# A change to a kernel

A Trainium2 kernel in Tile. Each change is traced through the code before it is run; then its result is given, and at the end why.

## The inputs

From the reference program:

~~~python
D_MODEL = 1024
BATCH = 1
SEQ = 1024
DEPTH = 1
D_MIX = 1024
POOL_WINDOWS = (2, 4, 8, 16)
POOL_WIDTH = 512
POOL_GROUP = POOL_WIDTH // len(POOL_WINDOWS)
N_HEADS = 8
N_KV_HEADS = 2
HEAD_DIM = 64
ATTN_WIDTH = N_HEADS * HEAD_DIM
KV_WIDTH = N_KV_HEADS * HEAD_DIM
N_IDX_HEADS = 8
IDX_DIM = 64
TOPK_MAX = 256
ROPE_THETA = 10000.0
Q_BLOCK = 128
EPS = 1e-6
SPLITS = (POOL_WIDTH, POOL_WIDTH, ATTN_WIDTH, KV_WIDTH, KV_WIDTH, ATTN_WIDTH,
          N_IDX_HEADS * IDX_DIM, IDX_DIM, N_IDX_HEADS)
D_IN_PROJ = 2888
kernel_name = "hybrid_pool_dsa_parallel_heads"
_drawn_inputs = setup_inputs
def setup_inputs(seed: int = 0) -> dict:
    key = jax.random.key(seed)
    ks = jax.random.split(key, 12)
    f32 = jnp.float32
    x = jax.random.normal(ks[0], (BATCH, SEQ, D_MODEL), f32)
    c = jax.random.normal(ks[1], (BATCH, D_MODEL), f32)
    norm_w = 1.0 + 0.1 * jax.random.normal(ks[2], (DEPTH, D_MODEL), f32)
    w_ada = jax.random.normal(ks[3], (DEPTH, D_MODEL, 3 * D_MODEL), f32) * D_MODEL ** -0.5
    b_ada = 0.01 * jax.random.normal(ks[4], (DEPTH, 3 * D_MODEL), f32)
    w_in = jax.random.normal(ks[5], (DEPTH, D_MODEL, D_IN_PROJ), f32) * D_MODEL ** -0.5
    q_norm_w = 1.0 + 0.1 * jax.random.normal(ks[6], (DEPTH, HEAD_DIM), f32)
    k_norm_w = 1.0 + 0.1 * jax.random.normal(ks[7], (DEPTH, HEAD_DIM), f32)
    w_pool = jax.random.normal(ks[8], (DEPTH, len(POOL_WINDOWS), POOL_GROUP, POOL_GROUP), f32) * POOL_GROUP ** -0.5
    pool_scale = 1.0 + 0.1 * jax.random.normal(ks[9], (DEPTH, POOL_WIDTH), f32)
    w_out = jax.random.normal(ks[10], (DEPTH, D_MIX, D_MODEL), f32) * D_MIX ** -0.5
    return {"x": x, "c": c, "norm_w": norm_w, "w_ada": w_ada, "b_ada": b_ada,
            "w_in": w_in, "q_norm_w": q_norm_w, "k_norm_w": k_norm_w,
            "w_pool": w_pool, "pool_scale": pool_scale, "w_out": w_out}
def setup_inputs(seed=0):
    import zlib
    import numpy as np
    out = dict(_drawn_inputs(seed))
    spreads = {}
    factors = {'b_ada': 5.547, 'q_norm_w': 8.0, 'k_norm_w': 8.0}
    for name, (base, spread) in spreads.items():
        noise = np.random.default_rng([zlib.crc32(name.encode()), seed]).standard_normal(out[name].shape)
        drawn = base * np.exp(spread * noise) if base else spread * noise
        out[name] = __import__('jax').numpy.asarray(drawn.astype(out[name].dtype))
    for name, factor in factors.items():
        out[name] = (out[name] * factor).astype(out[name].dtype)
    return out
~~~

## The kernel

This version passes the check below.

~~~python
from contextlib import ExitStack
import concourse.bass as bass
import concourse.tile as tile
from concourse import mybir
from concourse._compat import with_exitstack
F32 = mybir.dt.float32
F32R = mybir.dt.float32r
BF16 = mybir.dt.bfloat16
U16 = mybir.dt.uint16
I32 = mybir.dt.int32
AF = mybir.ActivationFunctionType
OP = mybir.AluOpType
AX = mybir.AxisListType
PSUM = bass.MemoryType.PSUM
P = 128
S = 1024
NT = 8
NH = 8
TOPK = 256
EPS = 1e-6
NEG = -3.0e38
MASK_NEG = -1.0e30
KVW = 328
NBIG = 35
WBUF = 4
KEYS = 33 * P
WORDER = [0, 9, 10, 11, 12, 13, 14, 15, 16, 1, 2, 3, 4, 5, 6, 7, 8]
SEL_RATE = 0.85
PV_LAG = 2
LEAD_S = 2
LEAD_E = 1
KEY_RATE = 0.6
POOLED_RATE = 0.7
ATTENDED_RATE = 0.25
SWAP16 = [(i + 16) % 32 for i in range(32)]
@with_exitstack
def hybrid_layer(ctx, tc, xT, cT, nwT, badaT, wada, wq3, wet, wkv, qnw, knw, wpool,
                 pscale, wout, cosT, sinT, cosS, sinS, wcnt, ident_in, rowk, outT):
    nc = tc.nc
    V, A, G, PE = nc.vector, nc.scalar, nc.gpsimd, nc.tensor
    ctx.enter_context(tc.manual_schedule())
    cp = ctx.enter_context(tc.tile_pool(name="const", bufs=1))
    sp = ctx.enter_context(tc.tile_pool(name="small", bufs=2))
    rp = ctx.enter_context(tc.tile_pool(name="ring", bufs=2))
    bp = ctx.enter_context(tc.tile_pool(name="big", bufs=NBIG))
    dp = ctx.enter_context(tc.tile_pool(name="spill", bufs=1, space=bass.MemoryType.DRAM))
    p1 = ctx.enter_context(tc.tile_pool(name="ps1", bufs=4, space=PSUM))
    p2 = ctx.enter_context(tc.tile_pool(name="ps2", bufs=2, space=PSUM))
    cnt = [0]
    def nm(s):
        cnt[0] += 1
        return f"{s}_{cnt[0]}"
    def big(dt=F32, w=1024, s="b"):
        return bp.tile([P, w], dt, tag="b", name=nm(s))
    def ring(tag, shape, dt, bufs, pool=None):
        return (pool or rp).tile(shape, dt, tag=tag, name=nm(tag), bufs=bufs)
    def load(src, w=1024):
        t = ring("ld", [P, w], F32, 2)
        nc.sync.dma_start(t, src)
        return t
    def stage(w=512, parts=P):
        return ring("st", [parts, w], F32, 3)
    def small(s, w, dt=F32, bufs=2):
        return sp.tile([P, w], dt, tag=s, name=nm(s), bufs=bufs)
    def bank(w=512):
        return p1.tile([P, w], F32, tag="m", name=nm("m"))
    def pair():
        return p2.tile([P, 1024], F32, tag="s", name=nm("s"))
    def const(shape, dt, src=None, s="c"):
        t = cp.tile(shape, dt, name=nm(s))
        if src is not None:
            nc.sync.dma_start(t, src)
        return t
    def mm(out, lhsT, rhs, start, stop):
        PE.matmul(out, lhsT, rhs, start=start, stop=stop)
    def split_pool(src, hi, lo):
        G.tensor_scalar(hi, src, 1.0, 1.0, op0=OP.mult, op1=OP.mult)
        G.tensor_tensor(lo, src, hi.bitcast(F32), op=OP.subtract)
    def split_act(src, hi, lo):
        A.copy(hi, src)
        V.tensor_tensor(lo, src, hi.bitcast(F32), op=OP.subtract)
    class Streams:
        def __init__(self):
            self.items = []
        def add(self, gen, rate=1.0):
            self.items.append([gen, rate, 0.0])
        def tick(self):
            for it in list(self.items):
                it[2] += it[1]
                while it[2] >= 1.0:
                    it[2] -= 1.0
                    if next(it[0], self) is self:
                        self.items.remove(it)
                        break
        def drain(self):
            while self.items:
                for it in self.items:
                    it[2] = 1.0 - it[1]
                self.tick()
    side = Streams()
    def run(main):
        for _ in main:
            settle()
            side.tick()
    late = []
    def settle():
        while late:
            late.pop(0)()
    def seq(*gens):
        for g in gens:
            yield from g
    def once(fn, *args):
        fn(*args)
        yield
    c_sb = const([P, 8], F32, cT)
    xt = []
    for j in range(NT):
        t = big(s="xt")
        nc.sync.dma_start(t, xT[j])
        xt.append(t)
        if j == 0:
            ident = const([P, P], F32, ident_in)
    nw_sb = const([P, 8], F32, nwT)
    bada_sb = const([P, 24], F32, badaT)
    ones = const([P, 1], F32)
    G.memset(ones, 1.0)
    eps_sb = const([P, 1], F32)
    G.memset(eps_sb, EPS)
    blk = const([P, 2], F32)
    G.memset(blk, 0.0)
    G.memset(blk[0:64, 0:1], 1.0)
    G.memset(blk[64:128, 1:2], 1.0)
    masks = {}
    for i in range(2):
        n = (i + 1) * P
        m = cp.tile([P, n], BF16, name=nm("mask"))
        G.memset(m, 0.0)
        G.affine_select(m[:, i * P:n], m[:, i * P:n], pattern=[[-1, P]], base=0, channel_multiplier=1,
                        compare_op=OP.is_ge, fill=MASK_NEG)
        masks[i] = m
    keys = const([P, KEYS], U16)
    def key(i):
        o = sum((q + 1) * P for q in range(2, i))
        return keys[:, o:o + (i + 1) * P]
    mod_sb = const([P, 24], F32)
    gs = const([P, 8], F32)
    scb = big(s="scb")
    rsb = big(s="rsb")
    def modulation(w, col):
        m = mod_sb[:, col:col + 1]
        V.scalar_tensor_tensor(w, w, 1.0, scb, op0=OP.mult, op1=OP.mult, accum_out=m)
        V.tensor_tensor(m, m, bada_sb[:, col:col + 1], op=OP.add)
    hhi, hlo = [], []
    whl, ada, q3 = {}, {}, {}
    def lead_loads(j):
        ada[j] = []
        for q in range(2):
            t = big(s="wa")
            nc.sync.dma_start(t, wada[2 * j + q])
            ada[j].append(t)
        if j % 2 == 0:
            q3[j // 2] = load(wq3[j // 2], 768)
    def lead_split(j):
        w = q3[j // 2][:, j % 2 * 384:(j % 2 + 1) * 384]
        whl[j] = (ring("wh", [P, 384], F32R, WBUF), ring("wl", [P, 384], F32R, WBUF))
        split_pool(w, *whl[j])
    def lead_mod(j):
        modulation(ada[j][0], 8 + j)
        V.scalar_tensor_tensor(gs[:, j:j + 1], mod_sb[:, 8 + j:9 + j], 1.0, nw_sb[:, j:j + 1],
                               op0=OP.add, op1=OP.mult)
        modulation(ada[j][1], j)
    def lead_hi(j, ps=None):
        xn = big(s="xn")
        hhi.append(big(F32R, s="hhi"))
        for c in ([slice(0, 512), slice(512, 1024)] if j == 0 else [slice(0, 1024)]):
            if ps is not None:
                V.tensor_tensor(xn[:, c], xt[j][:, c], ps[:, c], op=OP.mult)
            else:
                G.tensor_tensor(xn[:, c], xt[j][:, c], rsb[:, c], op=OP.mult)
            A.activation(xn[:, c], xn[:, c], AF.Identity, scale=gs[:, j:j + 1], bias=mod_sb[:, j:j + 1])
            A.copy(hhi[j][:, c], xn[:, c])
        return xn
    def lead_lo(j, xn):
        hlo.append(big(F32R, s="hlo"))
        V.tensor_tensor(hlo[j], xn, hhi[j].bitcast(F32), op=OP.subtract)
    acc3 = [pair(), pair()]
    acc3c = [bank(), bank()]
    def qcol(e, half):
        if e < 2:
            return acc3[e][:, half * 512:(half + 1) * 512]
        return acc3c[half]
    sc = const([P, 8], F32)
    A.activation(sc, c_sb, AF.Silu)
    warm = const([P, 1], F32)
    A.activation(warm, eps_sb, AF.Sqrt)
    ps_c = [bank(), bank()]
    for b in range(NT):
        PE.transpose(ps_c[b // 4][:, b % 4 * P:(b % 4 + 1) * P], sc[:, b:b + 1].to_broadcast([P, P]), ident)
    for b in range(2):
        V.tensor_copy(scb[:, b * 512:(b + 1) * 512], ps_c[b])
    acc = None
    for j in range(NT):
        sq = big(s="sq")
        A.activation(sq, xt[j], AF.Square)
        if acc is not None:
            V.tensor_tensor(acc, acc, sq, op=OP.add)
        else:
            acc = sq
    for j in range(3):
        lead_loads(j)
    lead_split(0)
    ps_r = bank(8)
    for b in range(NT):
        mm(ps_r[:, b:b + 1], acc[:, b * P:(b + 1) * P], ones, True, True)
    rs = const([P, 8], F32)
    lead_mod(0)
    A.activation(rs, ps_r, AF.Sqrt, scale=1.0 / 1024.0, bias=eps_sb)
    V.reciprocal(rs, rs)
    ps_b = pair()
    for b in range(NT):
        PE.transpose(ps_b[:, b * P:(b + 1) * P], rs[:, b:b + 1].to_broadcast([P, P]), ident)
    xn = lead_hi(0, ps_b)
    A.copy(rsb, ps_b)
    lead_split(1)
    lead_mod(1)
    wk, wkq = [], []
    def load_wk(t):
        n = len(range(3 * t, min(3 * t + 3, NT))) * KVW
        wkq.append((load(wkv[:, 3 * t * KVW:3 * t * KVW + n], n), n))
    def split_wk(t):
        w, n = wkq[t]
        hi, lo = big(F32R, n, "wkh"), big(F32R, n, "wkl")
        split_act(w, hi, lo)
        for q in range(n // KVW):
            wk.append((hi[:, q * KVW:(q + 1) * KVW], lo[:, q * KVW:(q + 1) * KVW]))
    for j in range(NT):
        nxt = None
        lead_lo(j, xn)
        if j + 1 < NT:
            nxt = lead_hi(j + 1)
        if j + 2 < NT:
            lead_split(j + 2)
            lead_mod(j + 2)
        if j + 3 < NT:
            lead_loads(j + 3)
        if 4 <= j < 7:
            load_wk(j - 4)
        if j >= 5:
            split_wk(j - 5)
        whi, wlo = whl[j]
        steps = [(whi, hhi[j], k, h) for k in range(1) for h in range(2)]
        order = [(k, h) for k in range(3) for h in range(2)]
        if j == 0:
            order = [(0, 0), (1, 0), (0, 1), (1, 1), (2, 0), (2, 1)]
        for k, half in order:
            wt, ht = ((whi, hhi[j]), (wlo, hhi[j]), (whi, hlo[j]))[k]
            for e in range(3):
                mm(qcol(e, half), wt[:, e * P:(e + 1) * P], ht[:, half * 512:(half + 1) * 512],
                   j == 0 and k == 0, j == NT - 1 and k == 2)
        xn = nxt
    tabs = {}
    for n, src in (("cos", cosT), ("sin", sinT)):
        tabs[n] = big(s=n)
        nc.sync.dma_start(tabs[n], src)
    cosS_sb = const([P, 8, 64], F32, cosS)
    sinS_sb = const([P, 8, 64], F32, sinS)
    rowk_sb = const([P, 18], F32, rowk)
    qnw_sb = const([P, 1], F32, qnw)
    knw_sb = const([P, 64], F32, knw)
    psc_sb = const([P, 4], F32, pscale)
    wcnt_sb = const([P, 4, 16], F32, wcnt)
    wp_sb = const([P, 4, P], F32, wpool)
    wt_load, wt_split = {}, {}
    def need_load(n):
        if n < 17 and n not in wt_load:
            wt_load[n] = load(wet[WORDER[n]])
    def need_split(c):
        n, kh = c // 2, c % 2
        if n < 17 and c not in wt_split:
            need_load(n)
            wt_split[c] = (ring("wh", [P, 512], F32R, WBUF), ring("wl", [P, 512], F32R, WBUF))
            split_pool(wt_load[n][:, kh * 512:(kh + 1) * 512], *wt_split[c])
    def etile(n, out_cb, grain=4):
        ps = [bank(), bank()]
        for kh in range(2):
            need_split(2 * n + kh)
            need_split(2 * n + kh + 1)
            need_load(n + 1)
            for half in range(2):
                if half == 1:
                    need_split(2 * n + kh + 2)
                for jj in range(4):
                    j = 4 * kh + jj
                    whi, wlo = wt_split[2 * n + kh]
                    for k, (wt, ht) in enumerate(((whi, hhi[j]), (wlo, hhi[j]), (whi, hlo[j]))):
                        mm(ps[half], wt[:, jj * P:(jj + 1) * P], ht[:, half * 512:(half + 1) * 512],
                           j == 0 and k == 0, j == NT - 1 and k == 2)
                    if (jj + 1) % grain == 0:
                        if kh == 1 and jj == 3:
                            late.append(lambda half=half: out_cb(half, ps[half]))
                        yield
    def rotate(x, n0):
        xs = x[:, n0:]
        n = S - n0
        cos_sb, sin_sb = tabs["cos"][:, n0:], tabs["sin"][:, n0:]
        sw = big(w=n, s="sw")
        V.stream_shuffle(sw, xs, SWAP16)
        yield
        G.tensor_tensor(xs, xs, cos_sb, op=OP.mult)
        G.tensor_tensor(sw, sw, sin_sb, op=OP.mult)
        yield
        V.tensor_tensor(xs, xs, sw, op=OP.add)
    def stack(x, ta, tb):
        A.copy(ta[0:64], x[0:64])
        A.copy(tb[64:128], x[64:128])
        V.tensor_tensor(ta[64:128], x[0:64], ta[0:64].bitcast(F32), op=OP.subtract)
        V.tensor_tensor(tb[0:64], x[64:128], tb[64:128].bitcast(F32), op=OP.subtract)
    def rope_rows(src, out):
        t2 = stage().rearrange("p (s d) -> p s d", s=8)
        s5 = src.rearrange("p s (a h i) -> p s a h i", a=2, h=2)
        t5 = t2.rearrange("p s (a h i) -> p s a h i", a=2, h=2)
        c5 = sinS_sb.rearrange("p s (a h i) -> p s a h i", a=2, h=2)
        for h in range(2):
            for aa in range(2):
                V.tensor_tensor(t5[:, :, aa, h, :], s5[:, :, aa, 1 - h, :], c5[:, :, aa, h, :], op=OP.mult)
        V.tensor_tensor(src, src, cosS_sb, op=OP.mult)
        for d in range(2):
            V.tensor_tensor(out[:, :, d, :], src, t2, op=OP.add)
    def dup_transpose(rows, hi, lo):
        ps = pair()
        for st in range(NT):
            PE.transpose(ps[:, st * P:(st + 1) * P], rows[:, st, :], ident)
        yield
        split_act(ps, hi, lo)
    vrow = big(s="vrow")
    krow = big(s="krow")
    kirow = stage()
    wi = const([P, 8, 8], F32)
    def key_value_rows():
        for st in range(NT):
            ps = bank(KVW)
            for j in range(NT):
                hi, lo = wk[j]
                for k, (ht, wt) in enumerate(((hhi[j], hi), (hlo[j], hi), (hhi[j], lo))):
                    mm(ps, ht[:, st * P:(st + 1) * P], wt, j == 0 and k == 0, j == NT - 1 and k == 2)
            def cb(st=st, ps=ps):
                A.copy(krow[:, st * P:(st + 1) * P], ps[:, 0:128])
                A.copy(vrow[:, st * P:(st + 1) * P], ps[:, 128:256])
                A.copy(kirow[:, st * 64:(st + 1) * 64], ps[:, 256:320])
                A.mul(wi[:, st, :], ps[:, 320:328], 0.125 * 8 ** -0.5)
            late.append(cb)
            if st >= 5:
                need_load(0)
            if st == 6:
                need_split(0)
            yield
    qi = []
    def index_queries(x):
        yield from rotate(x, 256)
        yield
        ta, tb = big(F32R, S - 256, "qi"), big(F32R, S - 256, "qi")
        stack(x[:, 256:], ta, tb)
        qi.extend((ta, tb))
        yield
    qi_x = []
    for e in range(3):
        x = big(s="qix")
        if e < 2:
            A.copy(x, acc3[e])
        else:
            for half in range(2):
                A.copy(x[:, half * 512:(half + 1) * 512], qcol(e, half))
        qi_x.append(x)
    def gate_mods():
        for b in range(NT):
            modulation(load(wada[16 + b]), 16 + b)
            yield
    side.add(seq(*[index_queries(x) for x in qi_x]), 1.4)
    side.add(gate_mods(), 1.0)
    run(key_value_rows())
    settle()
    x3 = big(s="qix")
    ki_hi, ki_lo = big(F32R, s="kih"), big(F32R, s="kil")
    kid = ring("kt", [P, S], F32, 2).rearrange("p (s t d) -> p s t d", s=8, t=2)
    side.add(once(rope_rows, kirow.rearrange("p (s d) -> p s d", s=8), kid))
    run(etile(0, lambda half, ps: A.copy(x3[:, half * 512:(half + 1) * 512], ps)))
    side.drain()
    side.add(seq(dup_transpose(kid.rearrange("p s t d -> p s (t d)"), ki_hi, ki_lo), index_queries(x3)))
    ga_d = dp.tile([P, 4, S], F32, name="ga_d")
    mixp_d = dp.tile([P, 4, S], F32, name="mixp_d")
    def gates(e, grain=4):
        def cb(half, ps):
            t = stage()
            A.activation(t, ps, AF.Silu)
            late.append(lambda: nc.sync.dma_start(ga_d[:, e, half * 512:(half + 1) * 512], t))
        return etile(1 + e, cb, grain)
    run(gates(0))
    side.drain()
    score = {}
    s23 = big(w=896, s="score")
    score[2], score[3] = s23[:, 0:384], s23[:, 384:896]
    for i in range(4, NT):
        score[i] = big(w=(i + 1) * P, s="score")
    def index_scores():
        for i in (7, 6, 5, 4, 3, 2):
            n = (i + 1) * P
            for h in range(NH):
                ps = pair()
                qh = qi[h][:, i * P - 256:(i + 1) * P - 256]
                for c0 in range(0, n, 512):
                    c1 = min(n, c0 + 512)
                    mm(ps[:, c0:c1], qh, ki_hi[:, c0:c1], True, False)
                    mm(ps[:, c0:c1], qh, ki_lo[:, c0:c1], False, True)
                r = ring("kt", [P, S], F32, 2)
                A.activation(r[:, :n], ps[:, :n], AF.Relu)
                if h == 0:
                    V.tensor_scalar(score[i], r[:, :n], wi[:, i, 0:1], None, op0=OP.mult)
                else:
                    V.scalar_tensor_tensor(score[i], r[:, :n], wi[:, i, h:h + 1], score[i],
                                           op0=OP.mult, op1=OP.add)
                yield
            d = score[i][:, i * P:n]
            G.affine_select(d, d, pattern=[[-1, P]], base=0, channel_multiplier=1,
                            compare_op=OP.is_ge, fill=NEG)
    side.add(seq(gates(1, 1), gates(2, 1)), 2.0 / 3)
    run(index_scores())
    side.drain()
    tiles = list(range(2, NT))
    on_act = (6, 7)
    nt = len(tiles)
    def selection():
        W = [(i + 1) * P for i in tiles]
        c0, neg, sgn, kc = (small(s, nt, bufs=1) for s in ("c0", "neg", "sgn", "kc"))
        for q, i in enumerate(tiles):
            A.activation(ring("junk", [P, W[q]], BF16, 2), score[i], AF.Sign,
                         accum_out=c0[:, q:q + 1])
        yield
        V.tensor_tensor(neg, c0, rowk_sb[:, 0:nt], op=OP.is_lt)
        V.tensor_scalar(sgn, neg, -2.0, 1.0, op0=OP.mult, op1=OP.add)
        V.tensor_tensor(kc, neg, rowk_sb[:, nt:2 * nt], op=OP.mult)
        V.tensor_tensor(kc, kc, rowk_sb[:, 2 * nt:3 * nt], op=OP.add)
        def magnitude(q, i):
            m = ring("kt", [P, W[q]], F32, 2)
            A.activation(m, score[i], AF.Relu, scale=sgn[:, q:q + 1])
            return m.bitcast(U16)
        for q, i in enumerate(tiles):
            m = magnitude(q, i)
            V.tensor_copy(key(i), m[:, 1::2])
            yield
        def bisect(nbits, out):
            a0 = tiles.index(on_act[0])
            x = small("x", nt)
            V.memset(x[:, 0:a0], float(1 << (nbits - 1)))
            V.memset(x[:, a0:nt], float(1 << (nbits - 1)) - 0.5)
            for b in range(nbits - 1, -1, -1):
                c = small("c", nt)
                for q, i in enumerate(tiles):
                    if i in on_act:
                        A.activation(ring("ajunk", [P, W[q]], BF16, 1), key(i), AF.Sign,
                                     bias=x[:, q:q + 1], scale=-1.0, accum_out=c[:, q:q + 1])
                    else:
                        V.tensor_scalar(ring("junk", [P, W[q]], BF16, 2), key(i), x[:, q:q + 1], None,
                                        op0=OP.is_lt, op1=OP.add, accum_out=c[:, q:q + 1])
                yield
                a, y = small("a", nt), small("y", nt)
                if b:
                    V.tensor_scalar(y, x, -float(1 << (b - 1)), None, op0=OP.add)
                    x = small("x", nt)
                else:
                    V.tensor_scalar(y[:, 0:a0], x[:, 0:a0], -1.0, None, op0=OP.add)
                    V.tensor_scalar(y[:, a0:nt], x[:, a0:nt], -0.5, None, op0=OP.add)
                    x = out
                V.tensor_tensor(a, c, kc, op=OP.is_le)
                V.scalar_tensor_tensor(x, a, float(1 << b), y, op0=OP.mult, op1=OP.add)
        th, tl = small("th", nt, bufs=1), small("tl", nt, bufs=1)
        yield from bisect(15, th)
        for q, i in enumerate(tiles):
            m = magnitude(q, i)
            w, k2 = ring("selw", [P, W[q]], U16, 2), ring("selw", [P, W[q]], U16, 2)
            V.tensor_scalar(w, key(i), th[:, q:q + 1], 65535.0, op0=OP.is_gt, op1=OP.mult)
            V.scalar_tensor_tensor(k2, key(i), th[:, q:q + 1], m[:, 0::2], op0=OP.is_equal, op1=OP.mult)
            V.tensor_tensor(key(i), k2, w, op=OP.max)
            yield
        yield from bisect(16, tl)
        ti, tj = small("ti", nt, I32, 1), small("tj", nt, I32, 1)
        V.tensor_copy(ti, th)
        V.tensor_copy(tj, tl)
        V.tensor_scalar(ti, ti, 16, None, op0=OP.logical_shift_left)
        V.tensor_tensor(ti, ti, tj, op=OP.bitwise_or)
        nth = small("nth", nt, bufs=1)
        V.scalar_tensor_tensor(nth, ti.bitcast(F32), -1.0, sgn, op0=OP.mult, op1=OP.mult)
        sg = {}
        cg = small("cg", nt, bufs=1)
        def signs(q, i):
            sg[i] = ring("junk", [P, W[q]], BF16, 2)
            A.activation(sg[i], score[i], AF.Sign, bias=nth[:, q:q + 1], scale=1.0, accum_out=cg[:, q:q + 1])
        signs(0, tiles[0])
        for q, i in enumerate(tiles):
            if q + 1 < nt:
                signs(q + 1, tiles[q + 1])
            eq, cum = ring("selw", [P, W[q]], BF16, 2), ring("selw", [P, W[q]], U16, 2)
            V.tensor_scalar(eq, sg[i], 0.0, None, op0=OP.is_equal)
            V.tensor_tensor_scan(cum, eq, eq, 0.0, op0=OP.add, op1=OP.max)
            need = small("need", 1)
            V.tensor_scalar(need, cum[:, W[q] - 1:W[q]], cg[:, q:q + 1], 0.5, op0=OP.subtract, op1=OP.mult)
            V.tensor_scalar(need, need, float(TOPK - W[q] // 2), None, op0=OP.add)
            mk = key(i).bitcast(BF16)
            V.scalar_tensor_tensor(eq, cum, need, sg[i], op0=OP.is_le, op1=OP.add)
            V.tensor_scalar(mk, eq, 1.0, MASK_NEG, op0=OP.is_lt, op1=OP.mult)
            masks[i] = mk
            yield
    kT = []
    def attention_keys():
        ksq = big(s="ksq")
        kss = const([P, 16], F32)
        A.activation(ksq, krow, AF.Square)
        V.tensor_reduce(kss, ksq.rearrange("p (a d) -> p a d", d=64), axis=AX.X, op=OP.add)
        yield
        A.activation(kss, kss, AF.Sqrt, scale=1.0 / 64.0, bias=eps_sb)
        V.reciprocal(kss, kss)
        kn = krow.rearrange("p (a d) -> p a d", d=64)
        V.tensor_tensor(kn, kn, kss.unsqueeze(2).to_broadcast([P, 16, 64]), op=OP.mult)
        yield
        V.tensor_tensor(kn, kn, knw_sb.unsqueeze(1).to_broadcast([P, 16, 64]), op=OP.mult)
        yield
        k4 = krow.rearrange("p (s g d) -> p s g d", s=8, g=2)
        for g in range(2):
            kd = big(s="kd").rearrange("p (s t d) -> p s t d", s=8, t=2)
            rope_rows(k4[:, :, g, :], kd)
            yield
            yield
            kT.append((big(F32R, s="kh"), big(F32R, s="kl")))
            yield from dup_transpose(kd.rearrange("p s t d -> p s (t d)"), *kT[g])
            yield
    rsq = const([P, 8, 8], F32)
    q_d = dp.tile([P, 4, S], F32, name="q_d")
    def queries(e):
        sq, x = big(s="qsq"), big(s="qr")
        def after():
            pq = pair()
            for st in range(NT):
                mm(pq[:, st * 2:st * 2 + 2], sq[:, st * P:(st + 1) * P], blk, True, True)
            yield
            r = rsq[:, :, 2 * e:2 * e + 2]
            A.activation(r, pq[:, 0:16].rearrange("p (s h) -> p s h", h=2), AF.Sqrt, scale=1.0 / 64.0, bias=eps_sb)
            yield
            V.reciprocal(r, r)
            V.tensor_scalar(r, r, 0.125, None, op0=OP.mult)
            yield from rotate(x, 0)
            yield
            nc.sync.dma_start(q_d[:, e, :], x)
        def cb(half, ps):
            c = slice(half * 512, (half + 1) * 512)
            A.activation(sq[:, c], ps, AF.Square)
            A.activation(x[:, c], ps, AF.Copy, scale=qnw_sb)
            if half == 1:
                side.add(after(), 0.7)
        return etile(5 + e, cb)
    def pool_mixer(g):
        u, gp = big(s="u"), big(s="gp")
        def mix():
            cur = u
            win = 1
            for lv in range(g + 1):
                nx = big(s="nx")
                G.tensor_tensor(nx[:, win:], cur[:, win:], cur[:, 0:S - win], op=OP.add)
                G.tensor_copy(nx[:, 0:win], cur[:, 0:win])
                cur = nx
                win *= 2
                yield
            V.tensor_tensor(cur[:, 0:16], cur[:, 0:16], wcnt_sb[:, g, :], op=OP.mult)
            V.scalar_tensor_tensor(u, cur, 1.0 / win, u, op0=OP.mult, op1=OP.subtract)
            yield
            yield
            ps = pair()
            for half in range(2):
                c = slice(half * 512, (half + 1) * 512)
                mm(ps[:, c], wp_sb[:, g, :], u[:, c], True, True)
            yield
            for half in range(2):
                c = slice(half * 512, (half + 1) * 512)
                t = stage()
                V.scalar_tensor_tensor(t, ps[:, c], psc_sb[:, g:g + 1], gp[:, c], op0=OP.mult, op1=OP.mult)
                late.append(lambda c=c, t=t: nc.sync.dma_start(mixp_d[:, g, c], t))
            yield
        def cb_u(half, ps):
            A.copy(u[:, half * 512:(half + 1) * 512], ps)
        def cb_g(half, ps):
            A.activation(gp[:, half * 512:(half + 1) * 512], ps, AF.Silu)
            if half == 1:
                side.add(mix(), 1.0)
        yield from etile(9 + 2 * g, cb_u)
        yield from etile(10 + 2 * g, cb_g)
    vv = []
    def attention_values():
        for t in range(2):
            vv.append(big(F32R, s="vv"))
            v4 = vv[t].rearrange("p (a t d) -> p a t d", a=8, t=2)
            pv = vrow[:, t * 512:(t + 1) * 512].rearrange("p (a d) -> p a d", d=64)
            split_act(pv, v4[:, :, 0, :], v4[:, :, 1, :])
            yield
    side.add(selection(), SEL_RATE)
    side.add(attention_keys(), KEY_RATE)
    run(gates(3))
    for e in range(4):
        run(queries(e))
    side.add(attention_values(), 0.2)
    for g in range(4):
        run(pool_mixer(g))
    settle()
    mixa = {}
    qs, gates_in = {}, {}
    def queries_of(i):
        x = ring("kt", [P, 4, P], F32, 2)
        nc.sync.dma_start(x, q_d[:, :, i * P:(i + 1) * P])
        yield
        qq = big(F32R, s="qq").rearrange("p (e t s) -> p e t s", e=4, t=2)
        stack(x, qq[:, :, 0, :], qq[:, :, 1, :])
        qs[i] = qq
    def scores_of(i, g):
        n = (i + 1) * P
        qq = qs[i]
        mx, nb = small("mx", 4, bufs=4), small("nb", 4, bufs=4)
        per = min(4, 1024 // n)
        ex = []
        for q in range(4):
            ps = pair()
            qh = qq[:, 2 * g + q // 2, q % 2, :]
            for c0 in range(0, n, 512):
                c1 = min(n, c0 + 512)
                mm(ps[:, c0:c1], qh, kT[g][0][:, c0:c1], True, False)
                mm(ps[:, c0:c1], qh, kT[g][1][:, c0:c1], False, True)
            if q % per == 0:
                slot = big(w=per * n, s="ex")
            e = slot[:, (q % per) * n:(q % per + 1) * n]
            V.tensor_tensor_reduce(e, ps[:, :n], masks[i], scale=1.0, scalar=NEG,
                                   op0=OP.add, op1=OP.max, accum_out=mx[:, q:q + 1])
            ex.append(e)
            yield
        V.scalar_tensor_tensor(nb, mx, -1.0, rsq[:, i, 4 * g:4 * g + 4], op0=OP.mult, op1=OP.mult)
        qs[i, g] = (ex, nb)
    def softmax_of(i, g):
        ex, nb = qs[i, g]
        if g == 0:
            gates_in[i] = big(w=512, s="gt").rearrange("p (e s) -> p e s", e=4)
            nc.sync.dma_start(gates_in[i], ga_d[:, :, i * P:(i + 1) * P])
        sm, ri = small("sume", 4, bufs=4), small("ri", 4, bufs=4)
        for q in range(4):
            h = 4 * g + q
            A.activation(ex[q], ex[q], AF.Exp, bias=nb[:, q:q + 1], scale=rsq[:, i, h:h + 1],
                         accum_out=sm[:, q:q + 1])
            V.reciprocal(ri[:, q:q + 1], sm[:, q:q + 1])
            G.tensor_scalar(ex[q], ex[q], ri[:, q:q + 1], 1.0, op0=OP.mult, op1=OP.mult)
            yield
    def values_of(i, g):
        c = i // 4
        ex = qs[i, g][0]
        gt = gates_in[i]
        if (c, g) not in mixa:
            mixa[c, g] = (big(F32R, s="mah"), big(F32R, s="mal"))
        mh, ml = (t.rearrange("p (e s) -> p e s", e=2) for t in mixa[c, g])
        ot = bank()
        pws = []
        def pv(kb):
            vt = vv[kb // 4][:, (kb % 4) * 256 + g * P:(kb % 4) * 256 + (g + 1) * P]
            mm(ot, vt, pws[kb][:, 0, :], kb == 0, False)
            mm(ot, vt, pws[kb][:, 1, :], False, kb == i)
        for kb in range(i + 1):
            pt = bank()
            for q in range(4):
                PE.transpose(pt[:, q * P:(q + 1) * P], ex[q][:, kb * P:(kb + 1) * P], ident)
            pw = big(F32R, s="pw").rearrange("p (t n) -> p t n", t=2)
            pws.append(pw)
            split_act(pt, pw[:, 0, :], pw[:, 1, :])
            if kb >= PV_LAG:
                pv(kb - PV_LAG)
            yield
        for kb in range(max(0, i + 1 - PV_LAG), i + 1):
            pv(kb)
        yield
        ob = stage(parts=64)
        om = stage(256)
        A.copy(ob, ot[64:128, :])
        V.tensor_tensor(ob, ot[0:64, :], ob, op=OP.add)
        o4 = ob.rearrange("p (e t s) -> p e t s", e=2, t=2)
        om3 = om.rearrange("p (e s) -> p e s", e=2)
        for t in range(2):
            V.tensor_copy(om3[t * 64:(t + 1) * 64], o4[:, :, t, :])
        G.tensor_tensor(om3, om3, gt[:, 2 * g:2 * g + 2, :], op=OP.mult)
        yield
        s0 = (i % 4) * P
        V.tensor_copy(mh[:, :, s0:s0 + P], om3)
        V.tensor_tensor(ml[:, :, s0:s0 + P], om3, mh[:, :, s0:s0 + P].bitcast(F32), op=OP.subtract)
    y_d = dp.tile([P, NT, S], F32, name="y_d")
    mph, mpl = [], []
    wchunks = [(0, dt) for dt in range(NT)] + [(1, dt) for _ in range(2) for dt in range(NT)]
    wo, wo_s = {}, {}
    def wo_load(q):
        if q < len(wchunks) and q not in wo:
            kh, dt = wchunks[q]
            wo[q] = load(wout[dt][:, kh * 512:(kh + 1) * 512], 512)
    def wo_split(q):
        if q < len(wchunks) and q not in wo_s:
            wo_load(q)
            wo_s[q] = (ring("wh", [P, 512], F32R, WBUF), ring("wl", [P, 512], F32R, WBUF))
            split_pool(wo[q], *wo_s[q])
    def mixed_loads():
        for g in range(4):
            hi, lo, t = big(F32R, s="mph"), big(F32R, s="mpl"), load(mixp_d[:, g, :])
            yield
            split_pool(t, hi, lo)
            mph.append(hi)
            mpl.append(lo)
            yield
    def accumulate(ps, q, hi, lo, fine=2):
        whi, wlo = wo_s[q]
        for k in range(4):
            for t, (wt, mt) in enumerate(((whi, hi), (wlo, hi), (whi, lo))):
                mm(ps, wt[:, k * P:(k + 1) * P], mt[k], k == 0 and t == 0, k == 3 and t == 2)
            if (k + 1) % fine == 0:
                yield
    def finish(ps, xo, dt, out):
        V.scalar_tensor_tensor(xo, ps, mod_sb[:, 16 + dt:17 + dt], xo, op0=OP.mult, op1=OP.add)
        nc.sync.dma_start(out, xo)
    def project_pooled():
        for dt in range(NT):
            for q in range(dt, dt + 3):
                wo_split(q)
            wo_load(dt + 3)
            for c in range(2):
                cs = slice(c * 512, (c + 1) * 512)
                xo = big(w=512, s="xo")
                nc.sync.dma_start(xo, xT[dt, :, cs])
                ps = bank()
                yield from accumulate(ps, dt, [m[:, cs] for m in mph], [m[:, cs] for m in mpl])
                late.append(lambda ps=ps, xo=xo, dt=dt, cs=cs: finish(ps, xo, dt, y_d[:, dt, cs]))
    def project_attended(c):
        cs = slice(c * 512, (c + 1) * 512)
        hi = [mixa[c, g][0][:, e * 512:(e + 1) * 512] for g in range(2) for e in range(2)]
        lo = [mixa[c, g][1][:, e * 512:(e + 1) * 512] for g in range(2) for e in range(2)]
        for dt in range(NT):
            q0 = 8 + 8 * c + dt
            for q in range(q0, q0 + 3):
                wo_split(q)
            wo_load(q0 + 3)
            xo = big(w=512, s="xo")
            nc.sync.dma_start(xo, y_d[:, dt, cs])
            ps = bank()
            yield from accumulate(ps, q0, hi, lo)
            late.append(lambda ps=ps, xo=xo, dt=dt, cs=cs: finish(ps, xo, dt, outT[dt, :, cs]))
    def interleave(*gens):
        gens = [g for g in gens if g is not None]
        while gens:
            for g in list(gens):
                if next(g, gens) is gens:
                    gens.remove(g)
            yield
    units = [(i, g) for i in range(NT) for g in range(2)]
    nu = len(units)
    def stage_of(fn, u, first=False):
        if 0 <= u < nu and not (first and u % 2):
            return fn(units[u][0]) if first else fn(*units[u])
    side.add(seq(mixed_loads(), project_pooled()), POOLED_RATE)
    for u in range(-LEAD_S - 1, nu):
        if u == 8:
            side.drain()
            side.add(project_attended(0), ATTENDED_RATE)
        if u + LEAD_S >= 0 and u + LEAD_S < nu and units[u + LEAD_S][0] not in masks:
            side.drain()
        run(interleave(stage_of(values_of, u), stage_of(scores_of, u + LEAD_S), stage_of(softmax_of, u + LEAD_E),
                       stage_of(queries_of, u + LEAD_S + 1, True)))
    side.drain()
    run(project_attended(1))
    settle()
def _tables():
    import numpy as np
    half = 32
    e = -(np.arange(half, dtype=np.float32) / np.float32(half))
    freqs = (10000.0 ** e.astype(np.float64)).astype(np.float32)
    ang = np.arange(S, dtype=np.float32)[:, None] * freqs[None, :]
    cos = np.cos(ang.astype(np.float64)).astype(np.float32)
    sin = np.sin(ang.astype(np.float64)).astype(np.float32)
    ch = np.arange(64)
    f = (ch // 32) * 16 + ch % 16
    sign = np.where((ch % 32) < 16, -1.0, 1.0).astype(np.float32)
    cs = cos[:, f]
    sn = sin[:, f] * sign
    cosT = np.tile(cs.T, (2, 1))
    sinT = np.tile(sn.T, (2, 1))
    cosS = cs.reshape(8, P, 64).transpose(1, 0, 2)
    sinS = sn.reshape(8, P, 64).transpose(1, 0, 2)
    t = np.arange(16)
    wc = np.stack([w / np.minimum(t + 1, w) for w in (2, 4, 8, 16)]).astype(np.float32)
    wcnt = np.broadcast_to(wc[None], (P, 4, 16))
    w = np.arange(3, 9) * P
    f = np.where(w > 6 * P, 2, 1)
    rowk = np.concatenate([2 * TOPK - w, -f * (w - 255 - TOPK), w - f * TOPK])
    rowk = np.broadcast_to(rowk.astype(np.float32)[None], (P, 18))
    return dict(cosT=cosT, sinT=sinT, cosS=cosS, sinS=sinS, wcnt=wcnt,
                ident=np.eye(P, dtype=np.float32), rowk=rowk.astype(np.float32))
def _arrays(x, c, norm_w, w_ada, b_ada, w_in, q_norm_w, k_norm_w, w_pool, pool_scale, w_out):
    import numpy as np
    x, c, norm_w, w_ada, b_ada, w_in, q_norm_w, k_norm_w, w_pool, pool_scale, w_out = (
        np.asarray(a)[0] for a in (x, c, norm_w, w_ada, b_ada, w_in, q_norm_w, k_norm_w,
                                   w_pool, pool_scale, w_out))
    ch = np.arange(64)
    perm = (ch % 32 // 16) * 32 + (ch // 32) * 16 + ch % 16
    tb = _tables()
    a = {}
    a["xT"] = x.T.reshape(8, P, S)
    a["cT"] = c.reshape(8, P).T
    a["nwT"] = norm_w.reshape(8, P).T
    a["badaT"] = b_ada.reshape(24, P).T
    wt = w_ada.T.reshape(24, P, 1024)
    order = [b for j in range(8) for b in (8 + j, j)] + list(range(16, 24))
    a["wada"] = wt[order]
    sp = np.cumsum((512, 512, 512, 128, 128, 512, 512, 64, 8))
    u, gp, q, k, v, ga, qi, ki, wi = np.split(w_in, sp[:-1], axis=1)
    def heads(w):
        return w.reshape(1024, -1, 64)[:, :, perm].reshape(1024, -1)
    q, k, qi, ki = heads(q), heads(k), heads(qi), heads(ki)
    a["wq3"] = qi[:, :384].reshape(4, 2, P, 384).transpose(0, 2, 1, 3).reshape(4, P, 768)
    def et(w, e):
        return w[:, e * P:(e + 1) * P].reshape(8, P, P).transpose(1, 0, 2).reshape(P, 1024)
    tiles = [et(qi, 3)]
    for g in range(4):
        tiles += [et(u, g), et(gp, g)]
    tiles += [et(ga, e) for e in range(4)] + [et(q, e) for e in range(4)]
    a["wet"] = np.stack(tiles)
    kv = np.concatenate([k, v, ki, wi], axis=1)
    a["wkv"] = kv.reshape(8, P, KVW).transpose(1, 0, 2).reshape(P, 8 * KVW)
    a["qnw"] = np.tile(q_norm_w[perm], 2)[:, None]
    a["knw"] = np.broadcast_to(k_norm_w[perm][None], (P, 64))
    a["wpool"] = w_pool.transpose(1, 0, 2)
    a["pscale"] = pool_scale.reshape(4, P).T
    a["wout"] = np.stack([et(w_out, d) for d in range(8)])
    for n in ("cosT", "sinT", "cosS", "sinS", "wcnt", "ident", "rowk"):
        a[n] = tb[n]
    return {n: np.ascontiguousarray(t) for n, t in a.items()}
def kernel(**inputs):
    import numpy as np
    import concourse.bacc as bacc
    from concourse.bass_utils import run_bass_kernel_spmd
    arrays = _arrays(**inputs)
    nc = bacc.Bacc("TRN2", target_bir_lowering=False, num_devices=1)
    args = [nc.dram_tensor(n, t.shape, mybir.dt.from_np(t.dtype), kind="ExternalInput").ap()
            for n, t in arrays.items()]
    args.append(nc.dram_tensor("outT", (8, P, S), F32, kind="ExternalOutput").ap())
    with tile.TileContext(nc) as tc:
        hybrid_layer(tc, *args)
    r = run_bass_kernel_spmd(nc, [arrays], core_ids=[0])
    return np.ascontiguousarray(r.results[0]["outT"].reshape(1024, S).T).reshape(1, S, 1024)
~~~

## The check

Each version is built for the chip and then run in the instruction-level simulator with its race detector on. The run must end, and the outputs must be finite and agree with the reference within bounds. A version can fail by a data race, a semaphore race, a deadlock, NaN or inf, wrong values, a read of memory that it has not written, or a refusal by the build. The simulator fills memory that was never written with NaN and refuses most reads of bytes that still belong to an earlier tile. Tile gives a tile its slot at its first write; tiles of one tag take their slots in the order in which the code first writes them, while other ready work may be reordered; a deadlock over slots is found when the kernel is built.

## Change 1, to the kernel above

~~~diff
--- before.py
+++ after.py
@@ -29,7 +29,10 @@
 PV_LAG = 2
 LEAD_S = 2
 LEAD_E = 1
-KEY_RATE = 0.6
+KEY_RATE = 0.2
+DIRECT = (2, 3)
+PRE = -1
+PRE_RATE = 1.0
 POOLED_RATE = 0.7
 ATTENDED_RATE = 0.25
 SWAP16 = [(i + 16) % 32 for i in range(32)]
@@ -299,7 +302,7 @@
                         if kh == 1 and jj == 3:
                             late.append(lambda half=half: out_cb(half, ps[half]))
                         yield
-    def rotate(x, n0):
+    def rotate(x, n0, add):
         xs = x[:, n0:]
         n = S - n0
         cos_sb, sin_sb = tabs["cos"][:, n0:], tabs["sin"][:, n0:]
@@ -309,27 +312,27 @@
         G.tensor_tensor(xs, xs, cos_sb, op=OP.mult)
         G.tensor_tensor(sw, sw, sin_sb, op=OP.mult)
         yield
-        V.tensor_tensor(xs, xs, sw, op=OP.add)
+        add.tensor_tensor(xs, xs, sw, op=OP.add)
     def stack(x, ta, tb):
         A.copy(ta[0:64], x[0:64])
         A.copy(tb[64:128], x[64:128])
         V.tensor_tensor(ta[64:128], x[0:64], ta[0:64].bitcast(F32), op=OP.subtract)
         V.tensor_tensor(tb[0:64], x[64:128], tb[64:128].bitcast(F32), op=OP.subtract)
-    def rope_rows(src, out):
-        t2 = stage().rearrange("p (s d) -> p s d", s=8)
-        s5 = src.rearrange("p s (a h i) -> p s a h i", a=2, h=2)
-        t5 = t2.rearrange("p s (a h i) -> p s a h i", a=2, h=2)
-        c5 = sinS_sb.rearrange("p s (a h i) -> p s a h i", a=2, h=2)
-        for h in range(2):
-            for aa in range(2):
-                V.tensor_tensor(t5[:, :, aa, h, :], s5[:, :, aa, 1 - h, :], c5[:, :, aa, h, :], op=OP.mult)
-        V.tensor_tensor(src, src, cosS_sb, op=OP.mult)
-        for d in range(2):
-            V.tensor_tensor(out[:, :, d, :], src, t2, op=OP.add)
+    def rope_rows(src, t2, n):
+        sn = sinS_sb.unsqueeze(2).to_broadcast([P, 8, n, 64])
+        cs = cosS_sb.unsqueeze(2).to_broadcast([P, 8, n, 64])
+        for o in range(0, 64, 16):
+            f = o + 16 if o % 32 == 0 else o - 16
+            V.tensor_tensor(t2[:, :, :, o:o + 16], src[:, :, :, f:f + 16], sn[:, :, :, o:o + 16], op=OP.mult)
+        V.tensor_tensor(src, src, cs, op=OP.mult)
+        V.tensor_tensor(src, src, t2, op=OP.add)
     def dup_transpose(rows, hi, lo):
+        twice = big(s="twice")
+        A.copy(twice.rearrange("p (s t d) -> p s t d", s=8, t=2), rows.unsqueeze(2).to_broadcast([P, 8, 2, 64]))
+        yield
         ps = pair()
         for st in range(NT):
-            PE.transpose(ps[:, st * P:(st + 1) * P], rows[:, st, :], ident)
+            PE.transpose(ps[:, st * P:(st + 1) * P], twice[:, st * P:(st + 1) * P], ident)
         yield
         split_act(ps, hi, lo)
     vrow = big(s="vrow")
@@ -356,7 +359,7 @@
             yield
     qi = []
     def index_queries(x):
-        yield from rotate(x, 256)
+        yield from rotate(x, 256, V)
         yield
         ta, tb = big(F32R, S - 256, "qi"), big(F32R, S - 256, "qi")
         stack(x[:, 256:], ta, tb)
@@ -379,13 +382,29 @@
     side.add(gate_mods(), 1.0)
     run(key_value_rows())
     settle()
+    def key_norm():
+        ksq = big(s="ksq")
+        kss = const([P, 16], F32)
+        A.activation(ksq, krow, AF.Square)
+        V.tensor_reduce(kss, ksq.rearrange("p (a d) -> p a d", d=64), axis=AX.X, op=OP.add)
+        yield
+        A.activation(kss, kss, AF.Sqrt, scale=1.0 / 64.0, bias=eps_sb)
+        yield
+        V.reciprocal(kss, kss)
+        kn = krow.rearrange("p (a d) -> p a d", d=64)
+        V.tensor_tensor(kn, kn, kss.unsqueeze(2).to_broadcast([P, 16, 64]), op=OP.mult)
+        V.tensor_tensor(kn, kn, knw_sb.unsqueeze(1).to_broadcast([P, 16, 64]), op=OP.mult)
+        yield
+        view = "p (s g d) -> p s g d"
+        rope_rows(krow.rearrange(view, s=8, g=2), ksq.rearrange(view, s=8, g=2), 2)
+        yield
     x3 = big(s="qix")
     ki_hi, ki_lo = big(F32R, s="kih"), big(F32R, s="kil")
-    kid = ring("kt", [P, S], F32, 2).rearrange("p (s t d) -> p s t d", s=8, t=2)
-    side.add(once(rope_rows, kirow.rearrange("p (s d) -> p s d", s=8), kid))
+    ki3 = kirow.rearrange("p (s n d) -> p s n d", s=8, n=1)
+    side.add(once(rope_rows, ki3, stage().rearrange("p (s n d) -> p s n d", s=8, n=1), 1))
     run(etile(0, lambda half, ps: A.copy(x3[:, half * 512:(half + 1) * 512], ps)))
     side.drain()
-    side.add(seq(dup_transpose(kid.rearrange("p s t d -> p s (t d)"), ki_hi, ki_lo), index_queries(x3)))
+    side.add(seq(dup_transpose(ki3[:, :, 0, :], ki_hi, ki_lo), index_queries(x3), key_norm()))
     ga_d = dp.tile([P, 4, S], F32, name="ga_d")
     mixp_d = dp.tile([P, 4, S], F32, name="mixp_d")
     def gates(e, grain=4):
@@ -511,26 +530,10 @@
             yield
     kT = []
     def attention_keys():
-        ksq = big(s="ksq")
-        kss = const([P, 16], F32)
-        A.activation(ksq, krow, AF.Square)
-        V.tensor_reduce(kss, ksq.rearrange("p (a d) -> p a d", d=64), axis=AX.X, op=OP.add)
-        yield
-        A.activation(kss, kss, AF.Sqrt, scale=1.0 / 64.0, bias=eps_sb)
-        V.reciprocal(kss, kss)
-        kn = krow.rearrange("p (a d) -> p a d", d=64)
-        V.tensor_tensor(kn, kn, kss.unsqueeze(2).to_broadcast([P, 16, 64]), op=OP.mult)
-        yield
-        V.tensor_tensor(kn, kn, knw_sb.unsqueeze(1).to_broadcast([P, 16, 64]), op=OP.mult)
-        yield
         k4 = krow.rearrange("p (s g d) -> p s g d", s=8, g=2)
         for g in range(2):
-            kd = big(s="kd").rearrange("p (s t d) -> p s t d", s=8, t=2)
-            rope_rows(k4[:, :, g, :], kd)
-            yield
-            yield
             kT.append((big(F32R, s="kh"), big(F32R, s="kl")))
-            yield from dup_transpose(kd.rearrange("p s t d -> p s (t d)"), *kT[g])
+            yield from dup_transpose(k4[:, :, g, :], *kT[g])
             yield
     rsq = const([P, 8, 8], F32)
     q_d = dp.tile([P, 4, S], F32, name="q_d")
@@ -546,7 +549,7 @@
             yield
             V.reciprocal(r, r)
             V.tensor_scalar(r, r, 0.125, None, op0=OP.mult)
-            yield from rotate(x, 0)
+            yield from rotate(x, 0, G)
             yield
             nc.sync.dma_start(q_d[:, e, :], x)
         def cb(half, ps):
@@ -556,7 +559,10 @@
             if half == 1:
                 side.add(after(), 0.7)
         return etile(5 + e, cb)
+    mph, mpl = [None] * 4, [None] * 4
     def pool_mixer(g):
+        if g in DIRECT:
+            mph[g], mpl[g] = big(F32R, s="mph"), big(F32R, s="mpl")
         u, gp = big(s="u"), big(s="gp")
         def mix():
             cur = u
@@ -579,9 +585,12 @@
             yield
             for half in range(2):
                 c = slice(half * 512, (half + 1) * 512)
-                t = stage()
-                V.scalar_tensor_tensor(t, ps[:, c], psc_sb[:, g:g + 1], gp[:, c], op0=OP.mult, op1=OP.mult)
-                late.append(lambda c=c, t=t: nc.sync.dma_start(mixp_d[:, g, c], t))
+                V.scalar_tensor_tensor(gp[:, c], ps[:, c], psc_sb[:, g:g + 1], gp[:, c], op0=OP.mult, op1=OP.mult)
+            yield
+            if g in DIRECT:
+                split_pool(gp, mph[g], mpl[g])
+            else:
+                nc.sync.dma_start(mixp_d[:, g, :], gp)
             yield
         def cb_u(half, ps):
             A.copy(u[:, half * 512:(half + 1) * 512], ps)
@@ -605,9 +614,8 @@
     for e in range(4):
         run(queries(e))
     side.add(attention_values(), 0.2)
-    for g in range(4):
+    for g in range(3):
         run(pool_mixer(g))
-    settle()
     mixa = {}
     qs, gates_in = {}, {}
     def queries_of(i):
@@ -692,7 +700,6 @@
         V.tensor_copy(mh[:, :, s0:s0 + P], om3)
         V.tensor_tensor(ml[:, :, s0:s0 + P], om3, mh[:, :, s0:s0 + P].bitcast(F32), op=OP.subtract)
     y_d = dp.tile([P, NT, S], F32, name="y_d")
-    mph, mpl = [], []
     wchunks = [(0, dt) for dt in range(NT)] + [(1, dt) for _ in range(2) for dt in range(NT)]
     wo, wo_s = {}, {}
     def wo_load(q):
@@ -706,12 +713,12 @@
             split_pool(wo[q], *wo_s[q])
     def mixed_loads():
         for g in range(4):
-            hi, lo, t = big(F32R, s="mph"), big(F32R, s="mpl"), load(mixp_d[:, g, :])
-            yield
-            split_pool(t, hi, lo)
-            mph.append(hi)
-            mpl.append(lo)
-            yield
+            if g not in DIRECT:
+                mph[g], mpl[g] = big(F32R, s="mph"), big(F32R, s="mpl")
+                t = load(mixp_d[:, g, :])
+                yield
+                split_pool(t, mph[g], mpl[g])
+                yield
     def accumulate(ps, q, hi, lo, fine=2):
         whi, wlo = wo_s[q]
         for k in range(4):
@@ -760,15 +767,20 @@
     def stage_of(fn, u, first=False):
         if 0 <= u < nu and not (first and u % 2):
             return fn(units[u][0]) if first else fn(*units[u])
+    def unit(u):
+        if u + LEAD_S >= 0 and u + LEAD_S < nu and units[u + LEAD_S][0] not in masks:
+            side.drain()
+        return interleave(stage_of(values_of, u), stage_of(scores_of, u + LEAD_S), stage_of(softmax_of, u + LEAD_E),
+                          stage_of(queries_of, u + LEAD_S + 1, True))
+    side.add(seq(*[unit(u) for u in range(-LEAD_S - 1, PRE)]), PRE_RATE)
+    run(pool_mixer(3))
+    settle()
     side.add(seq(mixed_loads(), project_pooled()), POOLED_RATE)
-    for u in range(-LEAD_S - 1, nu):
+    for u in range(PRE, nu):
         if u == 8:
             side.drain()
             side.add(project_attended(0), ATTENDED_RATE)
-        if u + LEAD_S >= 0 and u + LEAD_S < nu and units[u + LEAD_S][0] not in masks:
-            side.drain()
-        run(interleave(stage_of(values_of, u), stage_of(scores_of, u + LEAD_S), stage_of(softmax_of, u + LEAD_E),
-                       stage_of(queries_of, u + LEAD_S + 1, True)))
+        run(unit(u))
     side.drain()
     run(project_attended(1))
     settle()
~~~

### Trace

1. The diff in order, facts only.
 - Constants: `KEY_RATE` 0.6 to 0.2; new `DIRECT = (2, 3)`, `PRE = -1`, `PRE_RATE = 1.0`.
 - `rotate` takes the engine of its last add: V for index queries, G for queries.
 - `rope_rows(src, t2, n)` rotates in place with [P,8,n,·] operands. `dup_transpose` gains a tag "b" tile `twice`.
 - `key_norm` leaves `attention_keys` for the side list of `gates(0)`. `kid` (tag "kt") goes; `kirow` (tag "st") lives longer.
 - `mix` writes `gp` in place, then either splits it into `mph[g], mpl[g]` or stores it to `mixp_d`.
 - `mixed_loads` handles only g = 0, 1. Units -3 and -2 run beside `pool_mixer(3)`.

2. Rotation values. The old code wrote offset a*32+h*16 from a*32+(1-h)*16. The new loop has o=0, f=16; o=16, f=0; o=32, f=48; o=48, f=32, the same pairs. All four products go to `t2` before `V.tensor_tensor(src, src, cs...)` changes `src`, so no changed value is read. In `key_norm`, `t2` is `ksq`, already consumed by `V.tensor_reduce`.

3. Are the operands legal? With n=2, `sn[:, :, :, o:o + 16]` has free steps 64, 0, 1, which do not merge: three free dims. The Trainium skill's DVE operand page calls the tensor-tensor layout three 3-D patterns, and its SBUF page says partitions come from dim 0 with a separate channel count. Three free dims therefore fit. The ScalarE copy into `twice` reads steps 64,0,1 or 128,0,1 and writes steps that merge; the SBUF page describes a 4-D tensor layout for an operand. The GpSimd add has only SBUF operands.

4. Who writes `kirow`, and is its slot safe? `settle()` runs the last callback before the rotation. Ring "st" has 3 slots, first written as `kirow`, `t2`, `gates(0)` half 0, then half 1. Half 1 needs one of the first three released. The last reader of `kirow` is the copy into `twice`, emitted at the first tick of `gates(0)`; half 1 comes at the fourth. Closed.

5. Is `krow` ready for `attention_keys`? `key_norm` is last in the seq beside `gates(0)`, and `side.drain()` follows, so every rotation is emitted before `index_scores`. The later transpose takes `k4[:, :, g, :]` twice per row, the same 128 columns as the old doubled output.

6. Ticks, counted from `run(gates(3))`: gates(3) 1-4, queries(e) 5-20, mixers 0, 1, 2 at 21-28, 29-36, 37-44, mixer 3 at 45-52. `attention_keys` at 0.2 steps at 5, 10, 15, 20, 25, 30, 35: kT[0] is written at 15 and kT[1] at 30. Its first reader, `scores_of(0,0)`, starts at 47. Closed.

7. Is `q_d` complete? `after(3)` joins before tick 20 at rate 0.7. Its six steps fall at 21, 22, 24, 25, 27, 28, the store last. `queries_of(0)` loads at 45. `rsq` is finished by then as well.

8. Pre-run units. The list comprehension calls `unit(-3)` and `unit(-2)` at once, but the bodies are lazy, and `units[0][0]` is 0, in `masks`, so nothing drains. Tick 45: load; 46: `stack`, `qs[0]` set; 47-50: the four score heads; 51: `nb` and `qs[0, 0]`; 52: the item ends. `run(unit(-1))` starts `softmax_of(0, 0)` afterwards, so its key exists. This closes by one tick, with exact increments of 1.0.

9. "kt" has 2 slots. The load `x` lives over ticks 45-46; a selection `magnitude` tile lives inside one step. At most two are live, so no cycle.

10. PSUM pairs, 2 slots. `dup_transpose` now holds one over ticks 10-15 and 25-30. `after(e)` holds one at 9-10, 13-14, 17-18, 21-22. `mix(0)` takes its pair at 31. At tick 10 two are live, never three. `mix(2)` holds 49-50 beside `scores_of`, which allocates and consumes one pair within a step; `mix(3)` holds 58-59 likewise. Closed.

11. Tag "b", 35 slots: can live tiles exceed that in emission order?
 - `index_scores`: hhi/hlo 16, cos, sin, vrow, krow 4, qi 8, ki 2, scores 5 = 35, exactly full. `twice` and `ksq` are dead, since `side.drain()` came first. Fits.
 - Tick 20: 16+5+4, kT[0] 2, three x, one sq, one sw, `twice` = 33.
 - Ticks 46-47: 16+5, kT 4, vv 2 = 27; plus qq and u2, gp2, two nx = 32; then with u3, ex and one nx at most 33.
 - Tick 51: at most 27 + qq + ex + u3 + gp3 + gp2 + mph[2] + mpl[2] = 34.
 - Tick 52 on: the last hhi/hlo matmuls have been emitted, freeing 16.
 - Tick 58: at most kT 4, vv 2, one score, three mph/mpl pairs 6, qq 1, ex 2, gt, pw, u3, gp3 = 20. Later units match the old code, since all eight mph/mpl tiles exist by then in both.

12. Are `mph[2]`, `mph[3]` written before they are read? `mix(2)` splits at 51. `mix(3)` joins before tick 52: four levels at 52-55, arithmetic 56, pause 57, matmul 58, scale 59, split 60. `mixed_loads` plus `project_pooled` start ticking at 53 at 0.7: steps at 54, 55, 57, 58 load and split g = 0, 1; the fifth falls at 60. `mix(3)` stands earlier in `side.items`, so its split is emitted first. The fifth step multiplies only k = 0, 1 (`fine=2`); `mt[3]` is first read in the sixth. The list is full by then: entries 2, 3 are set at the mixers' start, 0, 1 in `mixed_loads`. No `None` is sliced.

13. `mixp_d` for g = 0, 1: stores at ticks 33 and 42, loads from 54, on a Tile DRAM tile, so the dependency is tracked and waited for. Groups 2 and 3 are never written or loaded. `gp` in place is elementwise, with one PSUM tensor input, the limit the Trainium skill's PSUM page sets.

14. Drains. At u = 2 the mask test drains selection and projection as before; `mix(3)` is over by then. The `kss` tile has the same size in a new place, and no pool grew.

15. Forecast: the change holds. The riskiest access is the matmul read of `mph[3]`, closed by `side.items` order and `if (k + 1) % fine == 0`, with the tag "b" count of at most 34 at tick 51 second. What remains is a miscounted live tile or an operand-rank rule in the builder.

Verdict before the run: it passes the check (chance of passing: 87 in 100).

### Result

The version passed the check.

## Why change 1 passed

A near version deadlocked:

~~~text
DeadlockException: Deadlock detected!
Tile ld_875_3454 (needed by I-3455, InstDMACopy from kernel.py::62) is waiting for a slot of tag 'ld' of pool 'ring' (bufs=2); all of that tag's slots are held by ld_869_3442, ld_872_3448.
Tile st_867_3425 (needed by I-3428, InstTensorCopy from kernel.py::696) is waiting for a slot of tag 'st' of pool 'ring' (bufs=3); all of that tag's slots are held by st_864_3420, st_865_3422, st_866_3424.
If the tiles on a line above must be live at the same time, raise bufs= for their tag or give some of them another tag.
  line 861, in kernel: with tile.TileContext(nc) as tc:
~~~

From that version to this one:

~~~diff
--- before.py
+++ after.py
@@ -586,10 +586,10 @@
             for half in range(2):
                 c = slice(half * 512, (half + 1) * 512)
-                t = stage()
-                V.scalar_tensor_tensor(t, ps[:, c], psc_sb[:, g:g + 1], gp[:, c], op0=OP.mult, op1=OP.mult)
-                if g in DIRECT:
-                    late.append(lambda c=c, t=t: split_pool(t, mph[g][:, c], mpl[g][:, c]))
-                else:
-                    late.append(lambda c=c, t=t: nc.sync.dma_start(mixp_d[:, g, c], t))
+                V.scalar_tensor_tensor(gp[:, c], ps[:, c], psc_sb[:, g:g + 1], gp[:, c], op0=OP.mult, op1=OP.mult)
+            yield
+            if g in DIRECT:
+                split_pool(gp, mph[g], mpl[g])
+            else:
+                nc.sync.dma_start(mixp_d[:, g, :], gp)
             yield
         def cb_u(half, ps):
~~~

It could most easily have broken in the "st" ring, `bufs=3`. `PRE = -1` moves units -3 and -2 beside `pool_mixer(3)`, so `values_of(0, 0)` now meets `mix(3)`.

`mix(3)` scales at tick 59. In the near version it wrote two `stage()` tiles there and left their reader, `split_pool`, to `late`. `run` resumes the main generator before `settle()`, so `values_of` came next with `ob = stage(parts=64)` and `om = stage(256)`. The two `mix` tiles (likely st_864 and st_865) and `ob` (likely st_866) fill the ring. `om` is st_867, needed by I-3428, the `V.tensor_copy(om3[...])`. On Pool, `G.tensor_tensor(om3, ...)` was emitted before the `split_pool` that frees the first two slots: a cycle. The "ld" line is likely a consequence, since `wo` tiles are freed by Pool splits queued behind.

This version writes `gp[:, c]` in place and splits `gp` one step later, so `mix` takes no "st" slot. The deciding rule is from the code and the message: a slot's release must not stand, in its engine's order, behind an instruction that depends on the one waiting for the slot, unless another slot of that tag can come free. Here the wait is on Vector and the release stands behind its dependent on Pool. In the kernel before the change, units -3 and -2 ran after the mixers, so `mix(3)` was over before `values_of` began.

On a chip. No chip run of this version is shown, and a pass in the simulator leaves that open.

The trace in hindsight. The forecast was right, but no step asked about `mix` and `values_of` sharing the "st" ring. Step 4 covers that ring only for `kirow`; step 13 treats `gp` in place as an operand question. Steps 10 to 12 give the ticks (mix(3) scaling at 59, splitting at 60) that the near failure turns on.

Step 14 is false: "At u = 2 the mask test drains selection and projection". Selection has 1+6+15+6+16+6 = 50 yields; at rate 0.85 all masks exist by tick 59, and u = 2 starts later, so nothing drains there. The projection is drained at u == 8.

Step 3 reached operand fit by inference; the pass settles it for the build. The pass also shows that the slots of tag "b" suffice, but it does not confirm each count in step 11, whose highest is the 35 of 35 during `index_scores`.

To carry over. When a change makes two generators overlap that used to run apart, list every ring tag both write, and check that no deferred reader in `late` is emitted on its engine behind an instruction that depends on the other generator's wait for that tag's slot.
